# A change to a kernel

A Trainium2 kernel in raw Bass. Each change is traced through the code before it is run; then its result is given, and at the end why.

## The inputs

From the reference program:

~~~python
D_MODEL = 1024
BATCH = 1
SEQ = 256
DEPTH = 2
A_HEADS = 4
A_DK = 64
A_DV = 64
B_HEADS = 8
B_GROUPS = 2
B_HPG = B_HEADS // B_GROUPS
B_DH = 64
C_HEADS = 4
C_DH = 64
MIX_WIDTH = A_HEADS * A_DV + B_HEADS * B_DH + C_HEADS * C_DH
D_FF = 4 * D_MODEL
ROPE_THETA = 500000.0
ROT_DIM = B_DH // 4
EPS = 1e-6
NEG_BIG = -1e30
POS_BIG = 1e30
TINY = 1e-30
HGRN_CHUNK = 64
CMP_BLOCK = 32
CMP_STRIDE = 16
CMP_HIDDEN = 128
SEL_BLOCK = 64
SEL_TOPK = 16
WINDOW = 512
NSA_QBLOCK = 64
FOX_QBLOCK = 128
IN_SPLIT = (
    A_HEADS * A_DK, A_HEADS * A_DK, A_HEADS * A_DV, A_HEADS * A_DV,
    B_HEADS * B_DH,
    B_GROUPS * B_DH, B_GROUPS * B_DH,
    B_GROUPS * B_DH, B_GROUPS * B_DH,
    B_GROUPS * B_DH, B_GROUPS * B_DH,
    3 * B_HEADS,
    C_HEADS * C_DH, C_HEADS * C_DH, C_HEADS * C_DH, C_HEADS,
)
IN_WIDTH = sum(IN_SPLIT)
CTX_LEN = 256
GRID_W = 64
HALF = 0.5
D_FF_2 = 2816
N_ADA = 9
CONV_CH = 384
CONV_K = 31
N_HEADS = 8
Q_LORA = 384
KV_LORA = 256
QK_NOPE = 64
def setup_inputs(seed=0):
    out = dict(first_inputs(seed))
    for name, value in second_inputs(seed + 1).items():
        if name != "x":
            out[name + "_2"] = value
    return out
def setup_inputs(seed=0):
    import zlib
    import numpy as np
    out = dict(_drawn_inputs(seed))
    spreads = {}
    factors = {'norm1_g': 2.701,
     'hgrn_lb_logits': 4.128,
     'hgrn_onorm_g': 7.458,
     'nsa_qn_g': 8.0,
     'nsa_kn_g': 8.0,
     'nsa_cmp_pos': 8.0,
     'fox_qn_g': 8.0,
     'fox_kn_g': 8.0,
     'fox_fb': 54.104,
     'ctx_2': 8.0,
     'c_ctx_2': 3.484,
     'b_ada_2': 5.036,
     'g_ffn1_2': 8.0,
     'g_mix_2': 8.0,
     'b_dw_2': 63.257,
     'ln_g_conv_2': 64.0,
     'ln_b_conv_2': 64.0,
     'b_pw_conv_2': 50.68,
     'g_qnorm_2': 8.0,
     'w_uq_2': 4.855,
     'g_kvnorm_2': 8.0,
     'b_fourier_2': 57.067,
     'b_bgate_2': 41.358,
     'g_ffn2_2': 8.0,
     'g_final_2': 7.745}
    for name, (base, spread) in spreads.items():
        noise = np.random.default_rng([zlib.crc32(name.encode()), seed]).standard_normal(out[name].shape)
        drawn = base * np.exp(spread * noise) if base else spread * noise
        out[name] = jnp.asarray(drawn.astype(out[name].dtype))
    for name, factor in factors.items():
        out[name] = (out[name] * factor).astype(out[name].dtype)
    return out
~~~

## The kernel

This version passes the check below. Parts that the changes do not touch are left out, as marked.

~~~python
from contextlib import ExitStack
import itertools
import numpy as np
import concourse.bass as bass
from concourse import mybir
F32 = mybir.dt.float32
U32 = mybir.dt.uint32
F32R = mybir.dt.float32r
BF16 = mybir.dt.bfloat16
ALU = mybir.AluOpType
ACT = mybir.ActivationFunctionType
AX_X = mybir.AxisListType.X
P = 128
D = 1024
KT = D // P
T = 256
TT = T // P
DEPTH = 2
# ... lines 19 to 21 left out
DH = 64
# ... lines 23 to 29 left out
FF1 = 4 * D // P
# ... lines 31 to 35 left out
QH = 8
NOPE = 64
ROPE = 32
# ... lines 39 to 41 left out
COL_GROUP = 32
COL_GROUPS = 4
# ... lines 44 to 49 stand in the diff
class Segment:
    def __init__(self, pattern, chunk, times, at):
        self.pattern, self.chunk, self.times, self.at = pattern, chunk, times, at
class Group:
    def __init__(self, m, at, i, per):
        self.m, self.at, self.i, self.per = m, at, i, per
# ... lines 56 to 58 left out
        self.first, self.last = first, last
SLOTS = 4
SLOT_TILES = 8
# ... lines 62 to 73 left out
ADA_FROM = [0] + list(itertools.accumulate(ADA_QUADS))
# ... lines 75 to 78 left out
ALL_ROWS = 72 * DEPTH
ROWS_AT, ROW_STAGES = {}, (("ffn1", 0, FF2), ("ffn1_out", 0, KT), ("mrg_conv", 0, KT), ("mrg_four", 0, KT),
                           ("ffn2", 0, FF2), ("ffn2_out", 0, KT), ("ffn1", 1, FF2),
                           ("ffn1_out", 1, KT))
# ... lines 83 to 88 stand in the diff
def stream_plan():
    plan, chunk, group, split0 = {}, 0, 0, 0
    order = []
# ... lines 92 to 96 left out
        rows = (8,) if l == 0 else ()
# ... lines 98 to 104 left out
    for name, l, n, tiles, split in order:
        own = {"in_a": 1, "ffn1": 2, "ffn1_out": 3, "ffn2": 2, "ffn2_out": 3, "mrg_conv": 2,
               "mrg_four": 2}.get(name, len(tiles))
        early, shift = AHEAD.get((name, l), AHEAD.get(name, (1, 0)))
        plan[name, l] = Product(chunk, group, n, tiles, split, split0, own, early, shift)
        chunk += n * len(tiles)
# ... lines 111 to 116 stand in the diff
    return next(n for n in range(2, 2 * SLOTS + 1, 2) if n * chunks % SLOTS == 0)
def segments():
    out, seen, pos = [], {}, 0
    for lin in PLAN.values():
# ... lines 121 to 214 left out
    row, col = np.repeat(np.arange(T // 64), 64), np.tile(np.arange(64), T // 64)
# ... lines 216 to 228 left out
    rows = {}
# ... lines 230 to 296 left out
    rows = np.concatenate([a["w_ada_2"][l].T.reshape(72, P, 8, P) for l in range(DEPTH)], 0)
# ... lines 298 to 305 left out
        for which in range(2):
# ... lines 307 to 317 left out
        up = zip(tiles(a[f"w1_{name}_2"][l]), tiles(a[f"w3_{name}_2"][l]))
# ... lines 319 to 354 left out
class Semaphores:
    def __init__(self, sem):
# ... lines 357 to 363 left out
        self.ctx_in = sem("ctx_in")
        self.squares = sem("squares")
# ... lines 366 to 371 stand in the diff
        self.hn_rs = sem("hn_rs")
# ... lines 373 to 397 left out
        self.blocks = sem("blocks")
# ... lines 399 to 449 left out
        self.w_hi = sem("w_hi")
        self.w_lo = sem("w_lo")
        self.norm_value = sem("norm_value")
        self.norm_hi = sem("norm_hi")
        self.hid_lo = sem("hid_lo")
        self.split_normed = sem("split_normed")
# ... lines 456 to 458 left out
        self.mrg_lo = sem("mrg_lo")
# ... lines 460 to 464 left out
def kernel_program(nc, streams, consts, params, x_cm, ctx_cm, out_cm, blocks=(1, 2)):
    with ExitStack() as stack:
# ... lines 467 to 472 left out
        def sem(name):
            return stack.enter_context(nc.semaphore(name))
        ring_at = free[0]
        ring = [sb(f"ring{n}", [P, SLOT_TILES * P]) for n in range(SLOTS)]
        w_lo = [nc.alloc_sbuf_tensor_at(f"w_lo{n}", [P, SLOT_TILES * P], F32R, offset=ring_at + 4 * SLOT_TILES * P * n)
                for n in range(SLOTS)]
        w_hi = sb("w_hi", [P, SLOTS, SLOT_TILES * P], F32R)
        res = sb("res", [P, KT, 2 * T])
        hn_hi = sb("hn_hi", [P, KT, 2 * T], F32R)
        hn_lo = sb("hn_lo", [P, KT, 2 * T], F32R)
        hid = sb("hid", [P, FF2 * 2 * T])
        hid_at = free[0] - 4 * FF2 * 2 * T
        work_at = free[0]
        work = sb("work", [P, 14336])
        up_hi = nc.alloc_sbuf_tensor_at("up_hi", [P, FF1, T], F32R, offset=hid_at)
        up_lo = nc.alloc_sbuf_tensor_at("up_lo", [P, FF1, T], F32R, offset=work_at + 4 * 4608)
        hid_hi = nc.alloc_sbuf_tensor_at("hid_hi", [P, FF2, 2 * T], F32R, offset=hid_at)
        hid_lo_a = nc.alloc_sbuf_tensor_at("hid_lo_a", [P, FF2 - 2, 2 * T], F32R, offset=work_at + 4 * 4096)
        hid_lo_b = nc.alloc_sbuf_tensor_at("hid_lo_b", [P, 2, 2 * T], F32R, offset=work_at + 4 * 2048)
        mrg_hi = nc.alloc_sbuf_tensor_at("mrg_hi", [P, KT, 2 * T], F32R, offset=hid_at + 4 * 10 * 2 * T)
        mrg_lo = nc.alloc_sbuf_tensor_at("mrg_lo", [P, KT, 2 * T], F32R, offset=work_at + 4 * 4096)
# ... lines 494 to 503 left out
        masks_at = free[0] - 4 * P
# ... lines 505 to 510 stand in the diff
            for n in sizes:
# ... lines 512 to 523 left out
        ident, ones_d = const(0, "ident"), const(0, "ones_d")
# ... lines 525 to 545 left out
        (sm_b, pr_b, pt_b, rstd, lnb, fa_b, _, vtok_b, sg, kc, sga, mix_b, ada_row) = carve(
            work, [1024, 1024, 1024, 512, 512, 2048, 2048, 1792, 512, 512, 512, 2048, 512])
# ... lines 548 to 584 left out
        sumsq = rstd
# ... lines 586 to 588 left out
        used = [sem(f"used{s}") for s in range(SLOTS)]
        drained = [sem(f"drained{p}") for p in range(2)]
        s = Semaphores(sem)
        def turns(eng, lin, tail=0):
            per = period(lin.cpg)
            first = per if lin.chunk < SLOTS or lin.both_early else 0
            first = min(first, lin.n)
            end = (lin.n - tail) // per
            if end - first // per < 2:
                for m in range(lin.n):
                    yield Group(m, m, 0, per)
                return
            for m in range(first):
                yield Group(m, m, 0, per)
            with eng.Fori(first // per, end) as i:
                for j in range(per):
                    yield Group(i * per + j, j, i, per)
            for m in range(end * per, lin.n):
                yield Group(m, m, 0, per)
# ... lines 608 to 620 left out
        def slot_of(lin, g, c):
            return (lin.chunk + g.at * lin.cpg + c) % SLOTS
# ... lines 623 to 636 left out
        def wait_last(eng, lin):
            chunk = lin.chunk + (lin.n - 1) * lin.cpg + lin.own - 1
            eng.wait_ge(used[chunk % SLOTS], chunk // SLOTS + 1)
        def second_of(lin):
            if len(lin.split) > 1:
                return Group(0, 0, 0, period(lin.cpg)), lin.split[1]
            return Group(1, 1, 0, period(lin.cpg)), lin.split[0]
# ... lines 644 to 655 stand in the diff
                              ALU.subtract).then_inc(s.w_lo, 1)
        def first_split(split, eng, lin):
            split(eng, lin, Group(0, 0, 0, period(lin.cpg)), 0)
        def splits_ahead(split, eng, lin, g, following=None):
            for j in range(1, len(lin.split) + 1):
                split_ahead(split, eng, lin, g, j, following)
        def split_ahead(split, eng, lin, g, j, following=None):
# ... lines 663 to 673 left out
        def wait_split(pe, lin, g, c):
            pe.wait_ge(s.w_lo, split_number(lin, g, lin.split.index(c)) + 1)
        def split_product(pe, lin, g, c, dst, wait_part, x_hi, x_lo, start=True, stop=True, order=None, by_row=False):
            wait_split(pe, lin, g, c)
            slot = slot_of(lin, g, c)
            order = order or range(lin.tiles[c])
            def low_pass(k):
                if g.at == 0:
                    wait_part(0, k)
                pe.matmul(dst, w_lo[slot][:, k * P:(k + 1) * P], x_hi(k), start=(start and k == order[0]), stop=False)
            def high_passes(k):
                high = w_hi[:, slot, k * P:(k + 1) * P]
                pe.matmul(dst, high, x_hi(k), start=False, stop=False)
                if g.at == 0:
                    wait_part(1, k)
                return pe.matmul(dst, high, x_lo(k), start=False, stop=(stop and k == order[-1]))
            if by_row and g.at == 0:
                for k in order:
                    low_pass(k)
                    mm = high_passes(k)
            else:
                for k in order:
                    low_pass(k)
                for k in order:
                    mm = high_passes(k)
            mm.then_inc(used[slot_of(lin, g, c)], 1)
# ... lines 700 to 703 left out
        def parity(lin, g):
            return (lin.group + g.at) % 2
        def wait_banks(pe, lin, g):
            before = (lin.group + g.at) // 2 + g.i * (g.per // 2)
            if not (isinstance(before, int) and before == 0):
                pe.wait_ge(drained[parity(lin, g)], before)
        def wait_products(eng, lin, g):
            c = lin.own - 1
            eng.wait_ge(used[slot_of(lin, g, c)], turn_of(lin, g, c) + 1)
# ... lines 713 to 721 left out
        def modulation(l):
            return mods[:, l, :].rearrange("p (n k c) -> p n k c", n=9, k=8)
# ... lines 724 to 800 left out
        SHIFT, SCALE, GATE = (0, 3, 6), (1, 4, 7), (2, 5, 8)
        LAST_NORM = 5 * DEPTH
        OUT_LINS = [(a, l) for l in range(DEPTH) for a in ("wo", "down")] + [
            (a, l) for l in range(DEPTH) for a in ("ffn1_out", "mix_out", "ffn2_out")]
        def norm_width(n):
            return T if n < 2 * DEPTH or n >= LAST_NORM - 1 else 2 * T
        def is_split(n):
# ... lines 808 to 848 stand in the diff
                for k in range(KT):
                    pe.wait_ge(s.squares, k + 1)
                    mm = pe.matmul(mean_bank(0), ones_d, sq[:, k, 0:T], start=(k == 0), stop=(k == KT - 1))
                mm.then_inc(s.mean_sq, 1)
                return
            if is_late(n):
# ... lines 855 to 876 stand in the diff
                out.append(Unit("cmp", tt))
# ... lines 878 to 1227 left out
        MIX_PARTS = (slice(0, 2), slice(2, 6), slice(6, 8))
        def mix_part(k):
            return 1 if k < 2 else 2 if k < 6 else 3
        def mix_high(act, l, part):
            rows = MIX_PARTS[part]
            act.activation(hn_hi[:, rows, 0:T], mixt[:, rows, :], ACT.Copy).then_inc(s.mix_hi, 1)
        def mix_low(dve, l, part):
            rows = MIX_PARTS[part]
            dve.wait_ge(s.mix_hi, 3 * l + part + 1)
            dve.tensor_tensor(hn_lo[:, rows, 0:T], mixt[:, rows, :], hn_hi[:, rows, 0:T].bitcast(F32),
                              ALU.subtract).then_inc(s.mix_lo, 1)
# ... lines 1239 to 1245 stand in the diff
            dst = [bank[2 * parity(lin, at[0][0])][:, 0:w]]
            if at[1][0].m:
                dst.append(bank[2 * parity(lin, at[1][0])][:, 0:w])
                wait_banks(pe, lin, at[1][0])
            else:
                dst.append(bank[2 * parity(lin, at[0][0]) + 1][:, 0:w])
            wait_banks(pe, lin, at[0][0])
            slot = [slot_of(lin, *at[c]) for c in range(2)]
# ... lines 1254 to 1260 stand in the diff
                    pe.matmul(dst[c], w_hi[:, slot[c], k * P:(k + 1) * P], hn_hi[:, k, 0:w], start=False, stop=False)
# ... lines 1262 to 1271 stand in the diff
                if isinstance(g.m, int) and g.m < 2:
# ... lines 1273 to 1277 left out
        def hid_low(row):
            return hid_lo_a[:, row, :] if row < FF2 - 2 else hid_lo_b[:, row - FF2 + 2, :]
        def hidden_product(pe, lin, g, before, w):
            for c in range(lin.own):
                row = 8 * c
                split_product(pe, lin, g, c, bank[2 * parity(lin, g)][:, 0:w],
# ... lines 1284 to 1289 stand in the diff
                wait_banks(pe, lin, g)
                split_product(pe, lin, g, 0, bank[2 * parity(lin, g)][:, 0:T],
                              lambda part, k: pe.wait_ge((s.norm_hi, s.split_normed)[part], KT * n + k + 1),
# ... lines 1293 to 1295 left out
        def compress_pe(pe, l, m, lin, g, c):
            which, part = divmod(m, 4)
# ... lines 1298 to 1313 left out
        def block1_pe(pe, l):
# ... lines 1315 to 1389 left out
            for m in range(lin.n):
                g = Group(m, m, 0, period(1))
                wait_banks(pe, lin, g)
                split_product(pe, lin, g, 0, bank[2 * parity(lin, g)][:, 0:T],
                              lambda part, k: pe.wait_ge((s.mix_hi, s.mix_lo)[part], 3 * l + mix_part(k)),
# ... lines 1395 to 1400 stand in the diff
                    split_product(pe, lin, g, c, bank[2 * parity(lin, g)][:, 0:T],
                                  lambda part, k: pe.wait_ge(s.up_lo, FF1 * l + 8 * c + k + 1),
                                  lambda k: up_hi[:, 8 * c + k, :], lambda k: up_lo[:, 8 * c + k, :],
                                  start=(c == 0), stop=(c == lin.cpg - 1))
        def compress_row(act, l, which, lin, g, c):
            slot = slot_of(lin, g, c)
# ... lines 1407 to 1450 left out
        def block1_act(act, l):
# ... lines 1452 to 1541 left out
            for g, prev in turns_behind(act, lin):
                if prev is not None:
# ... lines 1544 to 1547 left out
                    if not (isinstance(prev.m, int) and prev.m < 2):
                        act.wait_ge(s.up_lo, prev.m + (FF1 * l - 1))
                    act.activation(tmp3[:, q, 0:T], tmp2[:, q, 0:T], ACT.Square).then_inc(s.up_v, 1)
                if g is not None:
                    splits_ahead(split_high, act, lin, g, PLAN["down", l])
# ... lines 1553 to 1558 stand in the diff
            if l < DEPTH - 1:
                return PLAN["in_t", l + 1]
            return PLAN["ffn1", 0] if 2 in blocks else None
# ... lines 1562 to 1573 left out
        def square(dve, k, c0, c1):
            dve.tensor_tensor(pr_b[:, c0:c1], res[:, k, c0:c1], res[:, k, c0:c1], ALU.mult)
            dve.drain()
            return dve.tensor_tensor(sumsq[:, c0:c1], sumsq[:, c0:c1], pr_b[:, c0:c1], ALU.add)
        def square_last(dve, c):
            t = slice(c * T, (c + 1) * T)
            dve.tensor_tensor(pr_b[:, t], res[:, KT - 1, t], res[:, KT - 1, t], ALU.mult).then_inc(s.squares, 1)
        def is_last(g):
            return isinstance(g.m, int) and g.m == KT - 1
# ... lines 1583 to 1605 stand in the diff
            if lin.split:
# ... lines 1607 to 1640 left out
        def block1_dve(dve, l):
# ... lines 1642 to 1731 left out
            if last:
                dve.wait_ge(s.ctx_in, 16)
                if 2 in blocks:
                    dve.wait_ge(s.consts2, 32)
                    dve.drain()
# ... lines 1737 to 1743 stand in the diff
                pool.wait_ge(s.blocks, 2 * l)
            pool.memset(sc_b, 0.0).then_inc(s.zeroed, 1)
            pool.wait_ge(s.zeroed, l + 1)
            pool.wait_ge(s.mean_sq, streams_before(2 * l) + 1)
# ... lines 1748 to 1750 left out
            for w in range(2):
                wait_drained(pool, PLAN["in_t", l], 14 + w)
                for g in range(2):
                    rows = slice(g * DH, g * DH + DH)
                    for h in range(2):
                        src = proj[rows, 14 + w, 16 * h:16 * h + 16 * N_CMP].rearrange("p (n l) -> p l n", l=16)
# ... lines 1757 to 1762 stand in the diff
            return 2 if l < DEPTH - 1 else 1
# ... lines 1764 to 1855 left out
        def rows_ready(dve, name, l):
# ... lines 1857 to 1873 left out
                halve_dve(dve, 1, 2)
# ... lines 1875 to 1893 stand in the diff
            dve.drain()
            for g in turns(dve, lin, tail=2):
                if lin.cpg > lin.own:
# ... lines 1897 to 1902 stand in the diff
                        t = slice(c * T, (c + 1) * T)
# ... lines 1904 to 1906 left out
                        if c == w // T - 1:
                            last.then_inc(drained[parity(lin, g)], 1)
# ... lines 1909 to 1911 left out
                for c in range(w // T):
                    t = slice(c * T, (c + 1) * T)
                    last = dve.scalar_tensor_tensor(out=res[:, g.m, t], in0=bank[2 * parity(lin, g)][:, t],
                                                    scalar=mod[:, GATE[which], g.m, c:c + 1], in1=res[:, g.m, t],
# ... lines 1916 to 1922 stand in the diff
            for j in (2, 3):
                split_ahead(split_low, dve, lin, g, j, following)
        def ffn_pe(pe, l, which):
# ... lines 1926 to 1941 stand in the diff
                    split_product(pe, lin, g, c, bank[2 * parity(lin, g) + c][:, 0:w], lambda part, k: None,
# ... lines 1943 to 1965 left out
        def after_ffn(l, which):
            if which == 0:
                return PLAN["conv_in", l]
            return PLAN["ffn1", l + 1] if l < DEPTH - 1 else None
        def ffn_dve(dve, l, which):
# ... lines 1971 to 1975 left out
            for g, prev in turns_behind(dve, lin):
                if g is not None:
                    split_ahead(split_low, dve, lin, g, 1, out)
                if prev is not None:
# ... lines 1980 to 1988 left out
                    dve.tensor_tensor(low[:, 0:w], tmp3[:, q, 0:w], hid_hi[:, prev.m, 0:w].bitcast(F32),
                                      ALU.subtract).then_inc(s.hid_lo, 1)
                if g is not None:
                    split_ahead(split_low, dve, lin, g, 2, out)
                    if lin.cpg > lin.own:
                        if l == 0 and which == 0 and isinstance(g.m, int) and g.m == 0:
                            dve.wait_ge(s.crow, 1)
# ... lines 1996 to 2002 stand in the diff
            u0 = sum(len(fourier_steps(i)) for i in range(l))
# ... lines 2004 to 2201 left out
        def key_pair(copy, eng, l, m, *how):
# ... lines 2203 to 2207 left out
            last.then_inc(drained[parity(lin, g)], 1)
        def block2_pe(pe, l):
            n = 2 * DEPTH + 3 * l
# ... lines 2211 to 2217 stand in the diff
            for m in range(lin.n):
# ... lines 2219 to 2289 left out
                    latent_values(pe, units, i - 2)
# ... lines 2291 to 2298 stand in the diff
            ffn_pe(pe, l, 2)
# ... lines 2300 to 2393 left out
        def block2_dve(dve, l):
# ... lines 2395 to 2466 left out
                between_units(branch_dve, dve, l, i)
# ... lines 2468 to 2476 stand in the diff
                pool.wait_ge(s.padded, l)
# ... lines 2478 to 2547 left out
        def _(dve):
# ... lines 2549 to 2567 left out
            else:
                dve.drain()
                for k in range(KT):
                    dve.tensor_copy(sq[:, k, 0:T], res[:, k, 0:T]).then_inc(s.final, 1)
        @block.gpsimd
        def _(pool):
            pool.wait_ge(s.consts, 32)
            for l in range(DEPTH):
# ... lines 2576 to 2587 stand in the diff
    from concourse import mybir as _mybir
# ... lines 2589 to 2604 left out
~~~

## The check

Each version is built for the chip and then run in the instruction-level simulator with its race detector on. The run must end, and the outputs must be finite and agree with the reference within bounds. A version can fail by a data race, a semaphore race, a deadlock, NaN or inf, wrong values, a read of memory that it has not written, or a refusal by the build. The simulator fills memory that was never written with NaN and refuses most reads of bytes that still belong to an earlier tile.

## Change 1, to the kernel above

~~~diff
--- before.py
+++ after.py
@@ -44,6 +44,7 @@
 class Product:
     def __init__(self, chunk, group, n, tiles, split, split0, own, early, shift):
         self.early, self.shift = early, shift
+        self.third_by_pool = False
         self.chunk, self.group, self.n, self.tiles, self.cpg = chunk, group, n, tiles, len(tiles)
         self.split, self.split0, self.own = split, split0, own
         self.both_early = (tiles[:2] == (8, 8) and split == (0, 1)) or (tiles == (8,) and split == (0,) and n > 10)
@@ -83,6 +84,9 @@
 for name, l, n in ROW_STAGES:
     ROWS_AT[name, l] = sum(ADA_CHUNKS) + sum(x[2] for x in ROW_STAGES[:len(ROWS_AT)])
 assert ROWS_AT["ffn1_out", 1] + KT - 2 == ALL_ROWS
+THIRD_BY_POOL = (("ffn1", 0), ("conv_in", 0), ("ffn2", 0), ("ffn1", 1), ("conv_in", 1))
+MEAN_BEHIND = 2
+VALUES_EARLY = 7
 AHEAD = {"in_t": (3, 1), "up": (3, 1), "down": (2, 1), ("ffn1", 0): (2, 0), ("ffn2", 0): (2, 0), ("conv_in", 0): (2, 0),
          ("ffn1", 1): (2, 0), ("conv_in", 1): (2, 0), ("ffn2", 1): (3, 1),
          ("ffn2_out", 1): (2, 1)}
@@ -111,6 +115,8 @@
         split0 += n * len(split)
         if name not in ("cmp", "ada", "uv"):
             group += n
+    for name, l in THIRD_BY_POOL:
+        plan[name, l].third_by_pool = True
     return plan
 PLAN = stream_plan()
 def period(chunks):
@@ -366,6 +372,13 @@
         self.mean_sq = sem("mean_sq")
         self.rstd = sem("rstd")
         self.row_sq = sem("row_sq")
+        self.half_out = sem("half_out")
+        self.ctx_sq = sem("ctx_sq")
+        self.ctx_ms = sem("ctx_ms")
+        self.ctx_rs = sem("ctx_rs")
+        self.ctx_v = sem("ctx_v")
+        self.ctx_hi = sem("ctx_hi")
+        self.ctx_lo = sem("ctx_lo")
         self.hn_sq = sem("hn_sq")
         self.hn_ms = sem("hn_ms")
         self.hn_ln = sem("hn_ln")
@@ -505,6 +518,10 @@
         mask_parts = nc.alloc_sbuf_tensor_at("mask_parts", [P, 2, P], BF16, offset=masks_at)
         ident_b, causal_b = mask_parts[:, 0, :], mask_parts[:, 1, :]
         sq = work[:, 4096:8192].rearrange("p (m t) -> p m t", t=2 * T)
+        mix_normed = work[:, 8192:12288].rearrange("p (m t) -> p m t", t=2 * T)
+        ctx_normed = hid[:, FF1 * T:(FF1 + KT) * T].rearrange("p (m t) -> p m t", t=T)
+        ctx_sum = hid[:, (FF1 + KT) * T:(FF1 + KT + 1) * T]
+        ctx_tmp = hid[:, (FF1 + KT + 1) * T:(FF1 + KT + 2) * T]
         bank = [stack.enter_context(nc.psum_tensor(f"bank{b}", [P, 512], F32)) for b in range(8)]
         def carve(buffer, sizes):
             at, out = 0, []
@@ -644,12 +661,17 @@
         def early_splits(split, eng, lin):
             for j in range(1, lin.early):
                 split(eng, lin, Group(0, 0, 0, period(lin.cpg)), j)
-        def split_low(eng, lin, g, j):
+        def split_low(eng, lin, g, j, third=False):
             n_split = len(lin.split)
             at = Group(g.m, g.at + j // n_split, g.i, g.per)
             c = lin.split[j % n_split]
             slot = slot_of(lin, at, c)
             number = split_number(lin, g, j)
+            if lin.third_by_pool and isinstance(number, int):
+                if number == lin.split0 + 2 and not third:
+                    return
+                if number in (lin.split0 + 2, lin.split0 + 3):
+                    eng.wait_ge(s.w_lo, number)
             eng.wait_ge(s.w_hi, number + 1)
             w = lin.tiles[c] * P
             eng.tensor_tensor(w_lo[slot][:, 0:w], ring[slot][:, 0:w], w_hi[:, slot, 0:w].bitcast(F32),
@@ -808,41 +830,69 @@
             return n < LAST_NORM
         def is_late(n):
             return n < 2 * DEPTH and n % 2 == 1
+        def is_halved(n):
+            return 2 * DEPTH < n < LAST_NORM - 1
+        def parts(n):
+            return 2 if is_halved(n) else 1
+        def means_of(n):
+            return 1 if n == 2 * DEPTH else norm_width(n) // T
+        def halved_before(n):
+            return sum(is_halved(i) for i in range(n))
+        def rows_before(n):
+            return KT * sum(parts(i) for i in range(n))
         def streams_before(n):
-            return sum(norm_width(i) // T for i in range(n))
+            return sum(means_of(i) for i in range(n))
         def squares_before(n):
             return (KT - 1) * n + streams_before(n)
         def mean_bank(c):
             return bank[7 - c][:, 0:T]
         def values_before(n):
-            return KT * (n - min(n, 2 * DEPTH) // 2)
+            return KT * sum(parts(i) for i in range(n) if not is_late(i))
+        def normed(n, c, k):
+            if n == 2 * DEPTH and c:
+                return ctx_normed[:, k, :]
+            rows = mix_normed if n == 2 * DEPTH + 2 else sq
+            return rows[:, k, c * T:(c + 1) * T]
+        def rstd_act(act, n, c):
+            t = slice(c * T, (c + 1) * T)
+            act.wait_ge(s.mean_sq, streams_before(n) + c + 1)
+            act.activation(lnb[:, t], mean_bank(c), ACT.Ln, bias=eps_col)
+            act.drain()
+            act.activation(rstd[:, t], lnb[:, t], ACT.Exp, scale=-0.5).then_inc(s.rstd, 1)
+        def shifted_high(act, n, c, k):
+            l, which = divmod(n - 2 * DEPTH, 3)
+            act.wait_ge(s.norm_value, values_before(n) + KT * c + k + 1)
+            act.activation(hn_hi[:, k, c * T:(c + 1) * T], normed(n, c, k), ACT.Identity,
+                           bias=modulation(l)[:, SHIFT[which], k, c:c + 1]).then_inc(s.norm_hi, 1)
         def norm_act(act, n, lin=None, before=None):
             w = norm_width(n)
             if n:
                 act.preload_act_table_set(LOG_EXP)
             if lin is not None:
                 early_splits(split_high, act, lin)
-                if before is not None:
+                if before is not None and not is_halved(n):
                     wait_last(act, before)
-            for c in range(w // T):
-                t = slice(c * T, (c + 1) * T)
-                act.wait_ge(s.mean_sq, streams_before(n) + c + 1)
-                act.activation(lnb[:, t], mean_bank(c), ACT.Ln, bias=eps_col)
-                act.drain()
-                act.activation(rstd[:, t], lnb[:, t], ACT.Exp, scale=-0.5).then_inc(s.rstd, 1)
             if n < 2 * DEPTH:
+                rstd_act(act, n, 0)
                 for k in range(KT):
                     act.wait_ge(s.norm_value, values_before(n) + k + 1)
                     act.activation(hn_hi[:, k, 0:w], sq[:, k, 0:w], ACT.Copy).then_inc(s.norm_hi, 1)
-            elif is_split(n):
-                l, which = divmod(n - 2 * DEPTH, 3)
-                for k in range(KT):
-                    act.wait_ge(s.norm_value, values_before(n) + k + 1)
-                    for c in range(w // T):
-                        t = slice(c * T, (c + 1) * T)
-                        last = act.activation(hn_hi[:, k, t], sq[:, k, t], ACT.Identity,
-                                              bias=modulation(l)[:, SHIFT[which], k, c:c + 1])
-                    last.then_inc(s.norm_hi, 1)
+                return
+            for c in range(parts(n)):
+                rstd_act(act, n, c)
+                if is_split(n):
+                    for k in range(KT):
+                        shifted_high(act, n, c, k)
+        def context_high(act, k):
+            act.wait_ge(s.ctx_v, k + 1)
+            act.activation(hn_hi[:, k, T:2 * T], ctx_normed[:, k, :], ACT.Identity,
+                           bias=modulation(0)[:, SHIFT[0], k, 1:2]).then_inc(s.ctx_hi, 1)
+        def context_rstd(act):
+            wait_last(act, PLAN["up", DEPTH - 1])
+            act.wait_ge(s.ctx_ms, 1)
+            act.activation(rstd[:, T:2 * T], mean_bank(1), ACT.Ln, bias=eps_col)
+            act.drain()
+            act.activation(rstd[:, T:2 * T], rstd[:, T:2 * T], ACT.Exp, scale=-0.5).then_inc(s.ctx_rs, 1)
         def norm_pe(pe, n):
             w = norm_width(n)
             if n == 0:
@@ -855,22 +905,37 @@
                 pe.wait_ge(s.squares, squares_before(n) + KT)
                 pe.matmul(mean_bank(0), ones_d, sumsq[:, 0:T], start=True, stop=True).then_inc(s.mean_sq, 1)
                 return
+            norm_mean(pe, n, 0)
+        def norm_mean(pe, n, c):
+            t = slice(c * T, (c + 1) * T)
             pe.wait_ge(s.squares, squares_before(n) + KT - 1)
-            for c in range(w // T):
-                pe.matmul(mean_bank(c), ones_d, sumsq[:, c * T:(c + 1) * T], start=True, stop=False)
-            for c in range(w // T):
-                pe.wait_ge(s.squares, squares_before(n) + KT + c)
-                pe.matmul(mean_bank(c), ones_d, pr_b[:, c * T:(c + 1) * T], start=False, stop=True).then_inc(s.mean_sq, 1)
-        def norm_low(dve, n, k):
-            w = norm_width(n)
-            dve.wait_ge(s.norm_hi, KT * n + k + 1)
+            pe.matmul(mean_bank(c), ones_d, sumsq[:, t], start=True, stop=False)
+            pe.wait_ge(s.squares, squares_before(n) + KT + c)
+            pe.matmul(mean_bank(c), ones_d, pr_b[:, t], start=False, stop=True).then_inc(s.mean_sq, 1)
+        def norm_value(dve, n, c, k):
             l, which = divmod(n - 2 * DEPTH, 3)
-            for c in range(w // T):
-                t = slice(c * T, (c + 1) * T)
-                last = dve.scalar_tensor_tensor(out=hn_lo[:, k, t], in0=sq[:, k, t],
-                                                scalar=modulation(l)[:, SHIFT[which], k, c:c + 1],
-                                                in1=hn_hi[:, k, t].bitcast(F32), op0=ALU.add, op1=ALU.subtract)
-            last.then_inc(s.split_normed, 1)
+            t = slice(c * T, (c + 1) * T)
+            dve.scalar_tensor_tensor(out=normed(n, c, k), in0=res[:, k, t], scalar=gs[:, which, k, c:c + 1],
+                                     in1=rstd[:, t], op0=ALU.mult, op1=ALU.mult).then_inc(s.norm_value, 1)
+        def norm_low(dve, n, c, k):
+            l, which = divmod(n - 2 * DEPTH, 3)
+            dve.wait_ge(s.norm_hi, rows_before(n) + KT * c + k + 1)
+            t = slice(c * T, (c + 1) * T)
+            dve.scalar_tensor_tensor(out=hn_lo[:, k, t], in0=normed(n, c, k),
+                                     scalar=modulation(l)[:, SHIFT[which], k, c:c + 1],
+                                     in1=hn_hi[:, k, t].bitcast(F32), op0=ALU.add,
+                                     op1=ALU.subtract).then_inc(s.split_normed, 1)
+        def context_value(dve, k):
+            if k == 0:
+                dve.wait_ge(s.ctx_rs, 1)
+            dve.scalar_tensor_tensor(out=ctx_normed[:, k, :], in0=res[:, k, T:2 * T], scalar=gs[:, 0, k, 1:2],
+                                     in1=rstd[:, T:2 * T], op0=ALU.mult, op1=ALU.mult).then_inc(s.ctx_v, 1)
+        def context_low(dve, k):
+            dve.wait_ge(s.ctx_hi, k + 1)
+            dve.scalar_tensor_tensor(out=hn_lo[:, k, T:2 * T], in0=ctx_normed[:, k, :],
+                                     scalar=modulation(0)[:, SHIFT[0], k, 1:2],
+                                     in1=hn_hi[:, k, T:2 * T].bitcast(F32), op0=ALU.add,
+                                     op1=ALU.subtract).then_inc(s.ctx_lo, 1)
         def units_block1(l):
             out = []
             for tt in range(TT):
@@ -1239,7 +1304,7 @@
         def input_product(pe, lin, g, c, dst, norm, w):
             def wait_part(part, k):
                 if c == 0:
-                    pe.wait_ge((s.norm_hi, s.split_normed)[part], KT * norm + k + 1)
+                    pe.wait_ge((s.norm_hi, s.split_normed)[part], rows_before(norm + 1) - KT + k + 1)
             split_product(pe, lin, g, c, dst, wait_part, normed_hi(w), normed_lo(w))
         def first_pair(pe, lin, n, w):
             at = [(Group(0, 0, 0, period(lin.cpg)), 0), second_of(lin)]
@@ -1254,7 +1319,7 @@
             for c in range(2):
                 pe.wait_ge(s.w_lo, lin.split0 + c + 1)
             for k in range(KT):
-                pe.wait_ge(s.norm_hi, KT * n + k + 1)
+                pe.wait_ge(s.norm_hi, rows_before(n) + k + 1)
                 for c in range(2):
                     pe.matmul(dst[c], w_lo[slot[c]][:, k * P:(k + 1) * P], hn_hi[:, k, 0:w],
                               start=(k == 0), stop=False)
@@ -1262,10 +1327,57 @@
             for c in range(2):
                 for k in range(KT):
                     if c == 0:
-                        pe.wait_ge(s.split_normed, KT * n + k + 1)
+                        pe.wait_ge(s.split_normed, rows_before(n) + k + 1)
                     mm = pe.matmul(dst[c], w_hi[:, slot[c], k * P:(k + 1) * P], hn_lo[:, k, 0:w],
                                    start=False, stop=(k == KT - 1))
                 mm.then_inc(used[slot[c]], 1)
+        def pair_by_halves(pe, lin, n, w):
+            g = Group(0, 0, 0, period(lin.cpg))
+            dst = [bank[2 * parity(lin, g) + j] for j in range(2)]
+            wait_banks(pe, lin, g)
+            slot = [slot_of(lin, g, j) for j in range(2)]
+            for j in range(2):
+                pe.wait_ge(s.w_lo, lin.split0 + j + 1)
+            context_first = n == 2 * DEPTH
+            order = (1, 0) if context_first else (0, 1)[0:w // T]
+            for i, c in enumerate(order):
+                t = slice(c * T, (c + 1) * T)
+                for k in range(KT):
+                    if context_first and c:
+                        pe.wait_ge(s.ctx_hi, k + 1)
+                    else:
+                        pe.wait_ge(s.norm_hi, rows_before(n) + KT * c + k + 1)
+                    for j in range(2):
+                        pe.matmul(dst[j][:, t], w_lo[slot[j]][:, k * P:(k + 1) * P], hn_hi[:, k, t],
+                                  start=(k == 0), stop=False)
+                        pe.matmul(dst[j][:, t], w_hi[:, slot[j], k * P:(k + 1) * P], hn_hi[:, k, t],
+                                  start=False, stop=False)
+                    if i == 0 and k == MEAN_BEHIND:
+                        norm_mean(pe, n, 0 if context_first else 1)
+                for k in range(KT):
+                    if context_first and c:
+                        pe.wait_ge(s.ctx_lo, k + 1)
+                    else:
+                        pe.wait_ge(s.split_normed, rows_before(n) + KT * c + k + 1)
+                    for j in range(2):
+                        mm = pe.matmul(dst[j][:, t], w_hi[:, slot[j], k * P:(k + 1) * P], hn_lo[:, k, t],
+                                       start=False, stop=(k == KT - 1))
+                        if k == KT - 1 and c == order[-1]:
+                            mm.then_inc(used[slot[j]], 1)
+        def half_product(pe, lin, g, c, dst, x_hi, x_lo, start, stop, mean=None):
+            wait_split(pe, lin, g, c)
+            slot, rows = slot_of(lin, g, c), lin.tiles[c]
+            for k in range(rows):
+                pe.matmul(dst, w_lo[slot][:, k * P:(k + 1) * P], x_hi(k), start=(start and k == 0), stop=False)
+            for k in range(rows):
+                high = w_hi[:, slot, k * P:(k + 1) * P]
+                pe.matmul(dst, high, x_hi(k), start=False, stop=False)
+                mm = pe.matmul(dst, high, x_lo(k), start=False, stop=(stop and k == rows - 1))
+                if mean is not None and k == 1:
+                    norm_mean(pe, mean, 0)
+            return mm
+        def whole_groups(lin):
+            return [Group(m, m, 0, period(lin.cpg)) for m in range(lin.n)]
         def dense_t(pe, lin, norm):
             w = norm_width(norm)
             for g in turns(pe, lin):
@@ -1284,6 +1396,22 @@
                               lambda part, k: pe.wait_ge(s.hid_lo, before + row + k + 1),
                               lambda k: hid_hi[:, row + k, 0:w], lambda k: hid_low(row + k)[:, 0:w],
                               start=(c == 0), stop=(c == lin.own - 1))
+        def hidden_by_halves(pe, lin, g, n):
+            for half, c in [(0, 0), (1, 0)] + [(h, c) for h in range(2) for c in range(1, lin.own)]:
+                t, row = slice(half * T, (half + 1) * T), 8 * c
+                mm = half_product(pe, lin, g, c, bank[2 * parity(lin, g) + half][:, t],
+                                  lambda k: hid_hi[:, row + k, t], lambda k: hid_low(row + k)[:, t],
+                                  c == 0, c == lin.own - 1, n if half and c == 1 else None)
+                if half:
+                    mm.then_inc(used[slot_of(lin, g, c)], 1)
+                elif c == lin.own - 1:
+                    mm.then_inc(s.half_out, 1)
+        def mixed_by_halves(pe, lin, g, n):
+            for half in range(2):
+                t = slice(half * T, (half + 1) * T)
+                mm = half_product(pe, lin, g, 0, bank[2 * parity(lin, g) + half][:, t], lambda k: mrg_hi[:, k, t], lambda k: mrg_lo[:, k, t],
+                                  True, True, n if half else None)
+                mm.then_inc(used[slot_of(lin, g, 0)] if half else s.half_out, 1)
         def up_pe(pe, l):
             lin, n = PLAN["up", l], 2 * l + 1
             for g in turns(pe, lin):
@@ -1395,6 +1523,9 @@
                               normed_hi(T), normed_lo(T))
             up_pe(pe, l)
             lin = PLAN["down", l]
+            if l == DEPTH - 1 and 2 in blocks:
+                pe.wait_ge(s.ctx_sq, 1)
+                pe.matmul(mean_bank(1), ones_d, ctx_sum, start=True, stop=True).then_inc(s.ctx_ms, 1)
             for g in turns(pe, lin):
                 wait_banks(pe, lin, g)
                 for c in range(lin.cpg):
@@ -1553,6 +1684,13 @@
                     if isinstance(g.m, int) and g.m == 3:
                         late_act(act, l)
             lin = PLAN["down", l]
+            if l == DEPTH - 1 and 2 in blocks:
+                context_rstd(act)
+                for g in whole_groups(lin):
+                    splits_ahead(split_high, act, lin, g, after_down(l))
+                    for k in range(2 * g.m, min(2 * g.m + 2, KT)):
+                        context_high(act, k)
+                return
             for g in turns(act, lin, tail=2):
                 splits_ahead(split_high, act, lin, g, after_down(l))
         def after_down(l):
@@ -1583,23 +1721,25 @@
         def down_to_residual(dve, l, context=False):
             lin, following = PLAN["down", l], after_down(l)
             dve.drain()
-            dve.memset(sumsq, 0.0)
+            dve.memset(sumsq[:, 0:T], 0.0)
             dve.drain()
             dve.wait_ge(s.rstd, streams_before(2 * l + 1) + 1)
-            for g in turns(dve, lin, tail=2):
+            for g in whole_groups(lin) if context else turns(dve, lin, tail=2):
                 q = parity(lin, g)
                 split_following(dve, lin, g, following)
+                if context:
+                    for k in range(2 * g.m, min(2 * g.m + 2, KT)):
+                        context_value(dve, k)
+                    for k in range(max(2 * g.m - 2, 0), min(2 * g.m, KT)):
+                        context_low(dve, k)
                 wait_products(dve, lin, g)
                 dve.tensor_tensor(tmp2[:, q, 0:T], bank[2 * q][:, 0:T], lnb[:, T:2 * T],
                                   ALU.mult).then_inc(drained[q], 1)
                 dve.drain()
                 dve.tensor_tensor(res[:, g.m, 0:T], tmp2[:, q, 0:T], res[:, g.m, 0:T], ALU.add)
-                if context and not is_last(g):
-                    square(dve, g.m, T, 2 * T)
                 dve.drain()
                 if is_last(g):
-                    for c in range(2 if context else 1):
-                        square_last(dve, c)
+                    square_last(dve, 0)
                 else:
                     square(dve, g.m, 0, T).then_inc(s.squares, 1)
         def split_following(dve, lin, g, following):
@@ -1737,7 +1877,7 @@
                     gain_dve(dve, 0, 0)
                     halve_dve(dve, 0, 0)
                     dve.drain()
-            down_to_residual(dve, l, context=last)
+            down_to_residual(dve, l, context=last and 2 in blocks)
         def block1_pool(pool, l):
             if l >= 1:
                 pool.wait_ge(s.mixa, l)
@@ -1757,6 +1897,19 @@
                         add = pos[rows, w, 16 * h:16 * h + 16].unsqueeze(2).broadcast_to([DH, 16, N_CMP])
                         last = pool.tensor_tensor(bc[rows, w, 16 * h:16 * h + 16, g, :], src, add, ALU.add)
                 last.then_inc(s.blocks, 1)
+            if l == DEPTH - 1 and 2 in blocks:
+                context_squares(pool)
+        def context_squares(pool):
+            pool.wait_ge(s.ctx_in, 16)
+            pool.wait_ge(s.squares, squares_before(2 * DEPTH - 1) + KT)
+            for k in range(KT):
+                row = res[:, k, T:2 * T]
+                last = pool.tensor_tensor(ctx_tmp if k else ctx_sum, row, row, ALU.mult)
+                pool.drain()
+                if k:
+                    last = pool.tensor_tensor(ctx_sum, ctx_sum, ctx_tmp, ALU.add)
+                    pool.drain()
+            last.then_inc(s.ctx_sq, 1)
         gs = gate_b.rearrange("p (n k c) -> p n k c", n=3, c=2)
         tmp4 = (rstd2, lnb2)
         def seqs(l):
@@ -1875,19 +2028,44 @@
             dve.drain()
         def gated_norm_dve(dve, l, which):
             n = 2 * DEPTH + 3 * l + which
-            w = norm_width(n)
             early_splits(split_low, dve, PLAN[("ffn1", "conv_in", "ffn2")[which], l])
+            dve.wait_ge(s.rstd, streams_before(n) + 1)
+            if not is_halved(n):
+                for k in range(KT):
+                    norm_value(dve, n, 0, k)
+                for k in range(KT):
+                    norm_low(dve, n, 0, k)
+                return
+            for k in range(VALUES_EARLY):
+                norm_value(dve, n, 0, k)
+            evict_half(dve, n, 1)
+            for k in range(VALUES_EARLY, KT):
+                norm_value(dve, n, 0, k)
             for k in range(KT):
-                for c in range(w // T):
-                    t = slice(c * T, (c + 1) * T)
-                    if k == 0:
-                        dve.wait_ge(s.rstd, streams_before(n) + c + 1)
-                    last = dve.scalar_tensor_tensor(out=sq[:, k, t], in0=res[:, k, t], scalar=gs[:, which, k, c:c + 1],
-                                                    in1=rstd[:, t], op0=ALU.mult, op1=ALU.mult)
-                last.then_inc(s.norm_value, 1)
+                norm_low(dve, n, 0, k)
+            dve.wait_ge(s.rstd, streams_before(n) + 2)
             for k in range(KT):
-                norm_low(dve, n, k)
-        def gated_add(dve, l, lin, which, w, following, w_next):
+                norm_value(dve, n, 1, k)
+            for k in range(KT):
+                norm_low(dve, n, 1, k)
+        def evict_half(dve, n, c):
+            l, which = divmod(n - 2 * DEPTH, 3)
+            lin, l, gate_row = ((PLAN["ffn2_out", max(l - 1, 0)], l - 1, 2), (PLAN["ffn1_out", l], l, 0),
+                                (PLAN["mix_out", l], l, 1))[which]
+            g = Group(KT - 1, KT - 1, 0, period(lin.cpg))
+            t = slice(c * T, (c + 1) * T)
+            if c:
+                wait_products(dve, lin, g)
+            else:
+                dve.wait_ge(s.half_out, halved_before(n) + 1)
+            one = dve.scalar_tensor_tensor(out=res[:, KT - 1, t], in0=bank[2 * parity(lin, g) + c][:, t],
+                                           scalar=modulation(l)[:, GATE[gate_row], KT - 1, c:c + 1],
+                                           in1=res[:, KT - 1, t], op0=ALU.mult, op1=ALU.add)
+            if c:
+                one.then_inc(drained[parity(lin, g)], 1)
+            dve.drain()
+            square_last(dve, c)
+        def gated_add(dve, l, lin, which, w, following, n_next):
             mod = modulation(l)
             dve.drain()
             dve.memset(sumsq, 0.0)
@@ -1897,6 +2075,9 @@
                     split_and_row(dve, l, which, lin, g, following)
                 else:
                     split_following(dve, lin, g, following)
+                if is_last(g) and is_halved(n_next):
+                    evict_half(dve, n_next, 0)
+                    continue
                 wait_products(dve, lin, g)
                 if is_last(g):
                     for c in range(w // T):
@@ -1916,7 +2097,7 @@
                                                     op0=ALU.mult, op1=ALU.add)
                 last.then_inc(drained[parity(lin, g)], 1)
                 dve.drain()
-                square(dve, g.m, 0, w_next).then_inc(s.squares, 1)
+                square(dve, g.m, 0, norm_width(n_next)).then_inc(s.squares, 1)
         def split_and_row(dve, l, which, lin, g, following):
             split_ahead(split_low, dve, lin, g, 1, following)
             row_dot(dve, lin, g, 3, row_of("ffn1_out" if which == 0 else "ffn2_out", l, g.m))
@@ -1926,16 +2107,20 @@
             n = 2 * DEPTH + 3 * l + which
             w = norm_width(n)
             lin = PLAN["ffn1" if which == 0 else "ffn2", l]
-            norm_pe(pe, n)
+            if n > 2 * DEPTH and not is_halved(n):
+                norm_pe(pe, n)
             gated_pair(pe, lin, n, w)
             lin = PLAN["ffn1_out" if which == 0 else "ffn2_out", l]
-            for g in turns(pe, lin):
+            for g in whole_groups(lin) if is_halved(n + 1) else turns(pe, lin):
                 wait_banks(pe, lin, g)
+                if is_halved(n + 1) and is_last(g):
+                    hidden_by_halves(pe, lin, g, n + 1)
+                    continue
                 hidden_product(pe, lin, g, FF2 * (2 * l + which // 2), w)
         def gated_pair(pe, lin, n, w):
             for g in turns(pe, lin):
                 if isinstance(g.m, int) and g.m == 0:
-                    first_pair(pe, lin, n, w)
+                    (pair_by_halves if n == 2 * DEPTH or is_halved(n) else first_pair)(pe, lin, n, w)
                     continue
                 wait_banks(pe, lin, g)
                 for c in range(2):
@@ -1996,7 +2181,7 @@
                         row_dot(dve, lin, g, 2, row_of("ffn1" if which == 0 else "ffn2", l, g.m))
             rows_ready(dve, "ffn1" if which == 0 else "ffn2", l)
             n = 2 * DEPTH + 3 * l + which
-            gated_add(dve, l, out, which, w, after_ffn(l, which), norm_width(n + 1))
+            gated_add(dve, l, out, which, w, after_ffn(l, which), n + 1)
         def fourier_steps(l):
             first = [(1, c, tt, gp) for c in range(seqs(l)) for tt in range(TT) for gp in range(2)]
             steps = first + [(2, g, 0, 0) for g in range(G4)]
@@ -2211,7 +2396,6 @@
             if l == 0:
                 pe.wait_ge(s.consts2, 32)
             ffn_pe(pe, l, 0)
-            norm_pe(pe, n + 1)
             w = seqs(l) * T
             gated_pair(pe, PLAN["conv_in", l], n + 1, w)
             lin = PLAN["lat_in", l]
@@ -2291,8 +2475,11 @@
             for g in turns(pe, PLAN["mrg_mla", l]):
                 branch_pe(pe, l, 2, g)
             lin = PLAN["mix_out", l]
-            for g in turns(pe, lin):
+            for g in whole_groups(lin) if is_halved(n + 2) else turns(pe, lin):
                 wait_banks(pe, lin, g)
+                if is_halved(n + 2) and is_last(g):
+                    mixed_by_halves(pe, lin, g, n + 2)
+                    continue
                 split_product(pe, lin, g, 0, bank[2 * parity(lin, g)][:, 0:w],
                               lambda part, k: pe.wait_ge(s.mrg_lo, KT * l + k + 1),
                               lambda k: mrg_hi[:, k, 0:w], lambda k: mrg_lo[:, k, 0:w], by_row=True)
@@ -2468,9 +2655,10 @@
             for g in turns(dve, PLAN["mrg_mla", l], tail=2):
                 branch_dve(dve, l, 2, g)
             rows_ready(dve, "mrg_mla", l)
-            gated_add(dve, l, PLAN["mix_out", l], 1, w, PLAN["ffn2", l],
-                      norm_width(2 * DEPTH + 3 * l + 2))
+            gated_add(dve, l, PLAN["mix_out", l], 1, w, PLAN["ffn2", l], 2 * DEPTH + 3 * l + 2)
             ffn_dve(dve, l, 2)
+        def third_low(pool, lin):
+            split_low(pool, lin, Group(0, 0, 0, period(lin.cpg)), 2, third=True)
         def pad_pool(pool, l):
             wait_all_drained(pool, PLAN["ffn1_out", l])
             if l >= 1:
@@ -2576,12 +2764,16 @@
                 block1_pool(pool, l)
             if 2 in blocks:
                 for l in range(DEPTH):
+                    third_low(pool, PLAN["ffn1", l])
                     pad_pool(pool, l)
+                    third_low(pool, PLAN["conv_in", l])
                     if seqs(l) > 1:
                         pool.wait_ge(s.w_lo, PLAN["lat_in", l].split0)
                         for g in turns(pool, PLAN["lat_in", l]):
                             split_low(pool, PLAN["lat_in", l], g, 0)
                     branches_pool(pool, l)
+                    if l < DEPTH - 1:
+                        third_low(pool, PLAN["ffn2", l])
 def kernel(**inputs):
     import numpy as _np
     import concourse.bacc as _bacc
~~~

### Trace

1. Diff in order.
- Product, plan: `third_by_pool` for five products; constants `MEAN_BEHIND = 2`, `VALUES_EARLY = 7`.
- Semaphores: `half_out`, six `ctx_*`.
- Buffers: `mix_normed` = work[8192:12288]; `ctx_normed` = hid[8192:10240]; `ctx_sum` = hid[10240:10496]; `ctx_tmp` = hid[10496:10752].
- `split_low`: DVE skips split `split0 + 2`; `w_lo` waits added.
- Norm counters: `means_of`, `parts`, `rows_before`, `values_before`; ACT, PE and DVE norm code per half of T columns.
- PE: `pair_by_halves`, `hidden_by_halves`, `mixed_by_halves`, `half_product`.
- Block 1, last layer: context squares on Pool, mean on PE (bank 6), rstd on ACT, values and lows on DVE during `down`.
- `evict_half`, `gated_add(n_next)`; `third_low` on Pool.

2. Third split. For ffn1, numbers split0 and split0+1 come from DVE. Pool meets `eng.wait_ge(s.w_lo, number)` with split0+2, then waits `w_hi` and increments to split0+3. DVE returns before any increment at that number, and at split0+3 waits for split0+3. Increments therefore stay in one chain although two engines make them. Could a symbolic number make DVE do the third as well? The skip requires an int. DVE's `turns_behind` unrolls the first groups of ffn1 and ffn2, with per 4, and its `turns` over conv_in unrolls all three groups. The body of `split_ahead` is left out, so its exact j bounds cannot be confirmed here. Pool calls cover ffn1 0 and 1, conv_in 0 and 1, ffn2 0: exactly the tuple.

3. Pool order. `pad_pool` waits for all of `ffn1_out` drained before `third_low(conv_in)`. The last drain comes from `evict_half(n, 1)`, which DVE reaches after early splits of number split0+1 only; it needs no third. No cycle.

4. Counters. DEPTH = 2 gives halved n = 5, 6, 7, 8. n = 4 has one mean and one part; n = 5 to 8 two each; n = 9 one. `squares_before(4)` = 28 + 4 = 32; `down` adds 7 plus one `square_last`, giving 40 = `squares_before(5)` = 35 + 5. `norm_hi`: rows_before(5) = 40, rows_before(6) = 56, and each halved norm makes 16 increments. `values_before` drops the late norms 1 and 3, as before. These agree.

5. Context path. Pool waits `ctx_in` and the squares of norm 3, then squares eight rows with drains between dependent instructions, and signals `ctx_sq` on the last add. PE waits for it after `up_pe` and writes bank 6 into `ctx_ms`. ACT waits for the last `up` product, then Ln and Exp in place on rstd[:, T:2T]. Is that half overwritten? `dve.memset(sumsq[:, 0:T], 0.0)` now spares it, and the late scale sits in lnb[:, T:2T], untouched. up_hi ends at hid 32*256 = 8192, where `ctx_normed` begins; ctx_tmp ends at 10752 of 11264. Whether a left-out block 1 carving still uses those hid bytes cannot be seen; the norm 3 wait places the write after the mixer's output product.

6. Interleaving over `down`, eight groups. m = 0: DVE values 0, 1, no lows; ACT highs 0, 1 after `ctx_v`. m = 1: values 2, 3, lows 0, 1. m = 4: lows 6, 7; m = 5: range(8, 8), empty. DVE asks at m = 1 for highs that ACT makes at m = 0 from values DVE gave at m = 0. No cycle. `gain_dve` and `halve_dve` with a drain precede, so gs[:, 0] is written.

7. n = 4 pair. Order (1, 0): columns T:2T of both banks run to `stop` before columns 0:T start. Does the second start clear the first group's bits? It does, over the whole bank, but the Trainium skill's PSUM page says only bits go, not data, and the first group adds nothing more. At k = 2 `norm_mean(pe, 4, 0)` waits for squares that DVE finishes in `down`; the pair's splits come from DVE and ACT, neither behind the mean.

8. `hidden_by_halves`, own = 3: order (0,0), (1,0), (0,1), (0,2), (1,1), (1,2). Half 0 lies in bank 2p, half 1 in bank 2p+1, so the open groups never share a zero region and DVE's half-0 read is not in a bank PE writes. `half_out` fires at (0,2). At (1,1), k = 1, PE waits for half 0's last square; DVE's `evict_half(n, 0)` needs `half_out` and its own splits ahead. With a row chunk in the group, the next product's chunk 0 reuses slot C, freed by (1,0), already passed. Chunk 1 reuses C+1, freed at the end of (1,1), which needs DVE's half-0 square; DVE asks for that split only after `evict_half(n, 0)`. This closes.

9. Is `sq` overwritten while the output product still reads it? sq = work[4096:8192] is exactly hid_lo_a rows 0..7. Those are chunk 0, whose last reader is (1,0). The first `norm_value` follows rstd, which follows the mean matmul placed in (1,1); the TensorE page says matmuls complete in program order. Rows 8 up start at 8192, outside sq. For n = 6 mrg_lo fills 4096:8192 and stays live through half 1, so values go to `mix_normed` at 8192: disjoint.

10. sumsq is rstd. Half 0 of rstd is written after mean 0, half 1 after mean 1; `norm_value` half 0 reads only columns 0:T. `evict_half(n, 1)` writes pr_b[:, T:2T], while mean 0 reads pr_b[:, 0:T]. Row 7 of half 0 was drained before its square and its later value.

11. ACT lost `wait_last` for halved n. Its hn_hi writes wait for `norm_value`, hence for a PE mean that follows every earlier matmul on hn_hi. The missing wait is replaced.

12. Mean 1: PE asks at k = 2 of half 0, needing values 0..2; DVE gives seven before `evict_half(n, 1)`, whose product finished earlier on PE. ACT then needs value 7, which comes next on DVE. For n = 8, w = T gives order (0,), mean 1 is still issued at k = 2, and later products wait rows_before(9) - KT + k + 1.

13. `evict_half` mapping: n = 7 gives ffn2_out of layer 0, gate row 2; n = 8 gives ffn1_out of layer 1, gate 0. `half_out` waits 1..4 match the four increments. drained rises once per group. The final norm and n = 9 keep the plain path through `norm_pe`.

14. Operands: Pool touches SBUF only; new matmuls write at most 256 columns in one bank; no SBUF is added.

15. Weighing: no printed line leads to a failure. The riskiest access is DVE's write of `sq` over hid_lo_a during the last output product, closed by placing `norm_mean(pe, mean, 0)` after (1,0). The remaining risk is the hid bytes in block 1 and the left-out `split_ahead`. The forecast is a pass.

Verdict before the run: it passes the check (chance of passing: 79 in 100).

### Result

The version passed the check.

## Why change 1 passed

A near version failed with a data race:

~~~text
PsumBankConflict: PSUM bank conflict (core 0): DVE READ(bank2) and the earlier PE WRITE(bank2) both use PSUM bank 2, partitions 0-31, and nothing orders them: the earlier instruction is PE instruction #7099 and engine DVE is only synchronized with PE instructions through #7087.
Prior Instruction I-6472 :  PE Matmult out=[dt.float32@bank2_set+256:[[512, 128], [1, 256]]] in=[dt.float32r@hid_lo_a_66_set+4864:[[10240, 128], [1, 256]], dt.float32r@w_hi_57_set+1152:[[4096, 128], [1, 128]]] start_tensor_calc=False stop_tensor_calc=False tile_size=(128, 128) tile_position=(0, 0) 
[cut]
~~~

From that version to this one:

~~~diff
--- before.py
+++ after.py
@@ -1398,23 +1398,17 @@
                               start=(c == 0), stop=(c == lin.own - 1))
         def hidden_by_halves(pe, lin, g, n):
-            dst = bank[2 * parity(lin, g)]
-            split_product(pe, lin, g, 0, dst[:, :], None, lambda k: hid_hi[:, k, :], lambda k: hid_low(k),
-                          start=True, stop=False)
+            for half, c in [(0, 0), (1, 0)] + [(h, c) for h in range(2) for c in range(1, lin.own)]:
+                t, row = slice(half * T, (half + 1) * T), 8 * c
+                mm = half_product(pe, lin, g, c, bank[2 * parity(lin, g) + half][:, t],
+                                  lambda k: hid_hi[:, row + k, t], lambda k: hid_low(row + k)[:, t],
+                                  c == 0, c == lin.own - 1, n if half and c == 1 else None)
+                if half:
+                    mm.then_inc(used[slot_of(lin, g, c)], 1)
+                elif c == lin.own - 1:
+                    mm.then_inc(s.half_out, 1)
+        def mixed_by_halves(pe, lin, g, n):
             for half in range(2):
                 t = slice(half * T, (half + 1) * T)
-                for c in range(1, lin.own):
-                    row = 8 * c
-                    mm = half_product(pe, lin, g, c, dst[:, t], lambda k: hid_hi[:, row + k, t],
-                                      lambda k: hid_low(row + k)[:, t], False, half == 1 and c == lin.own - 1,
-                                      n if half and c == 1 else None)
-                    if half:
-                        mm.then_inc(used[slot_of(lin, g, c)], 1)
-                    elif c == lin.own - 1:
-                        mm.then_inc(s.half_out, 1)
-        def mixed_by_halves(pe, lin, g, n):
-            dst = bank[2 * parity(lin, g)]
-            for half in range(2):
-                t = slice(half * T, (half + 1) * T)
-                mm = half_product(pe, lin, g, 0, dst[:, t], lambda k: mrg_hi[:, k, t], lambda k: mrg_lo[:, k, t],
+                mm = half_product(pe, lin, g, 0, bank[2 * parity(lin, g) + half][:, t], lambda k: mrg_hi[:, k, t], lambda k: mrg_lo[:, k, t],
                                   True, True, n if half else None)
                 mm.then_inc(used[slot_of(lin, g, 0)] if half else s.half_out, 1)
@@ -2065,5 +2059,5 @@
             else:
                 dve.wait_ge(s.half_out, halved_before(n) + 1)
-            one = dve.scalar_tensor_tensor(out=res[:, KT - 1, t], in0=bank[2 * parity(lin, g)][:, t],
+            one = dve.scalar_tensor_tensor(out=res[:, KT - 1, t], in0=bank[2 * parity(lin, g) + c][:, t],
                                            scalar=modulation(l)[:, GATE[gate_row], KT - 1, c:c + 1],
                                            in1=res[:, KT - 1, t], op0=ALU.mult, op1=ALU.add)
~~~

The likeliest break is the last output group. DVE evicts columns 0:T while PE still accumulates T:2T. The line that keeps it right is `bank[2 * parity(lin, g) + half][:, t]`, read back through `bank[2 * parity(lin, g) + c][:, t]`: the halves sit in two banks. `half_out` orders DVE only after half 0's last matmul, so the half 1 matmuls that PE issues after it, up to the `norm_mean` that waits for half 0's square, stay unordered with that read.

The near version used `dst = bank[2 * parity(lin, g)]` for both halves. Its message shows this: DVE reads bank2 while PE #7099 writes `bank2_set+256`, and DVE is ordered only through #7087. Taken as element offsets, `hid_lo_a` +4864 is 9*512+256, row 9 in half 1, and `w_hi` +1152 is slot 1, tile 1. That is the chunk 1, k = 1 low product of half 1. The printed part of the message does not show the DVE instruction, but eight low passes and two pairs make it the twelfth matmul after half 0's last, which is the distance from #7087 to #7099. So DVE is ordered through the matmul that raises `half_out`, and the read is the half 0 eviction.

The rule comes from the message and from the Trainium skill's PSUM page: two engines collide on a bank and quadrant even in disjoint columns. The page's collision error on a chip was not run for this kernel. Bank reuse is closed by `drained`, raised only after the half 1 eviction.

The trace in hindsight. The forecast was right. Step 8 decided it: "DVE's half-0 read is not in a bank PE writes" is exactly what the near version lacked.

Step 12 is too broad in "later products wait rows_before(9) - KT + k + 1": it is false for the rest of `conv_in`, since `gated_pair` gives its later products `lambda part, k: None`. Only `input_product` holds that count, and its call lines are left out. The gated products need no such wait, because `pair_by_halves` has already waited for the columns they read. Step 5 misnames a target in "writes bank 6 into `ctx_ms`": the matmul writes bank 6 and raises the semaphore `ctx_ms`.

Step 2 rested on the left-out body of `split_ahead`, step 5 on left-out block 1 uses of `hid`, and step 8's closing on when the next product's split is asked for. The pass settles these for the simulator only.

To carry over. When a change lets one engine evict part of a PSUM result while TensorE still accumulates the rest, check that the two parts lie in different banks (or quadrants), since disjoint columns of one bank still conflict.
